# A change to a kernel

A Trainium2 kernel in raw Bass for eight cores. Each change is traced through the code before it is run; then its result is given, and at the end why.

## The inputs

From the reference program:

~~~python
D_MODEL = 1024
BATCH = 8
SEQ = 8192
DEPTH = 2
DEC_BATCH = 8
DEC_SEQ = 64
PAST_LEN = 4096
CHUNK = 64
N_AB_LAYERS = (DEPTH + 1) // 2
N_C_LAYERS = DEPTH // 2
D_REC = D_MODEL // 2
REC_HEADS = 8
REC_BLOCK = D_REC // REC_HEADS
REC_CONV = 4
LRU_C = 8.0
D_CONV = D_MODEL // 2
CONV_WIDTH = 31
N_HEADS = 16
N_KV = 4
GROUP = N_HEADS // N_KV
HEAD_DIM = 64
WINDOW = 128
WIN_CHUNKS = WINDOW // CHUNK
D_FF = ((8 * D_MODEL // 3 + 255) // 256) * 256
ALPHA = (2 * DEPTH) ** 0.25
BETA = (8 * DEPTH) ** -0.25
LN_EPS = 1e-5
NEG_INF = -1e30
D_IN_AB = 2 * D_REC + 2 * D_CONV
D_Q = N_HEADS * HEAD_DIM
D_KV = N_KV * HEAD_DIM
kernel_name = 'hybrid_rglru_conformer_swa_step'
def setup_inputs(seed: int = 0) -> dict:
    key = jax.random.key(seed)
    ks = iter(jax.random.split(key, 40))
    def nrm(shape, scale):
        return scale * jax.random.normal(next(ks), shape, jnp.float32)
    win_rows = min(WINDOW, PAST_LEN)
    ua = jax.random.uniform(next(ks), (N_AB_LAYERS, D_REC), jnp.float32, 0.9, 0.999)
    sig = ua ** (1.0 / LRU_C)
    rec_lambda = jnp.log(sig) - jnp.log1p(-sig)
    w_qk = nrm((N_C_LAYERS, D_MODEL, D_Q + D_KV), D_MODEL ** -0.5)
    w_v = nrm((N_C_LAYERS, D_MODEL, D_KV), BETA * D_MODEL ** -0.5)
    return {
        'x_prompt': nrm((BATCH, SEQ, D_MODEL), 1.0),
        'x_sample': nrm((DEC_BATCH, DEC_SEQ, D_MODEL), 1.0),
        'state_rec_h': nrm((N_AB_LAYERS, DEC_BATCH, D_REC), 0.5),
        'state_rec_conv': nrm((N_AB_LAYERS, DEC_BATCH, REC_CONV - 1, D_REC), 1.0),
        'state_cf_conv': nrm((N_AB_LAYERS, DEC_BATCH, CONV_WIDTH - 1, D_CONV), 1.0),
        'cache_k': nrm((N_C_LAYERS, DEC_BATCH, win_rows, N_KV, HEAD_DIM), 1.0),
        'cache_v': nrm((N_C_LAYERS, DEC_BATCH, win_rows, N_KV, HEAD_DIM), BETA),
        'w_in_ab': nrm((N_AB_LAYERS, D_MODEL, D_IN_AB), D_MODEL ** -0.5),
        'rec_conv_w': nrm((N_AB_LAYERS, REC_CONV, D_REC), REC_CONV ** -0.5),
        'rec_conv_b': nrm((N_AB_LAYERS, D_REC), 0.02),
        'rec_gate_a_w': nrm((N_AB_LAYERS, REC_HEADS, REC_BLOCK, REC_BLOCK), REC_BLOCK ** -0.5),
        'rec_gate_a_b': nrm((N_AB_LAYERS, D_REC), 0.02),
        'rec_gate_x_w': nrm((N_AB_LAYERS, REC_HEADS, REC_BLOCK, REC_BLOCK), REC_BLOCK ** -0.5),
        'rec_gate_x_b': nrm((N_AB_LAYERS, D_REC), 0.02),
        'rec_lambda': rec_lambda,
        'cf_conv_w': nrm((N_AB_LAYERS, CONV_WIDTH, D_CONV), CONV_WIDTH ** -0.5),
        'cf_conv_b': nrm((N_AB_LAYERS, D_CONV), 0.02),
        'cf_norm_g': 1.0 + nrm((N_AB_LAYERS, D_CONV), 0.02),
        'cf_norm_b': nrm((N_AB_LAYERS, D_CONV), 0.02),
        'w_out_ab': nrm((N_AB_LAYERS, D_REC + D_CONV, D_MODEL), BETA * (D_REC + D_CONV) ** -0.5),
        'w_qkv': jnp.concatenate([w_qk, w_v], axis=-1),
        'attn_sinks': nrm((N_C_LAYERS, N_HEADS), 0.5),
        'w_out_c': nrm((N_C_LAYERS, D_Q, D_MODEL), BETA * D_Q ** -0.5),
        'ln_mix_g': 1.0 + nrm((DEPTH, D_MODEL), 0.02),
        'ln_mix_b': nrm((DEPTH, D_MODEL), 0.02),
        'w_ff_gate': nrm((DEPTH, D_MODEL, D_FF), BETA * D_MODEL ** -0.5),
        'w_ff_up': nrm((DEPTH, D_MODEL, D_FF), BETA * D_MODEL ** -0.5),
        'w_ff_down': nrm((DEPTH, D_FF, D_MODEL), BETA * D_FF ** -0.5),
        'ln_ff_g': 1.0 + nrm((DEPTH, D_MODEL), 0.02),
        'ln_ff_b': nrm((DEPTH, D_MODEL), 0.02),
    }
~~~

## The kernel

This version passes the check below. Parts that the changes do not touch are left out, as marked.

~~~python
import contextlib
import numpy as np
import concourse.bass as bass
import concourse.mybir as mybir
from concourse.bass_utils import run_bass_kernel_spmd
F32 = mybir.dt.float32
BF16 = mybir.dt.bfloat16
AF = mybir.ActivationFunctionType
ALU = mybir.AluOpType
AX = mybir.AxisListType
D = 1024
SEQ = 8192
NCORE = 8
DEC = 64
# ... lines 15 to 22 left out
SB_BASE = 16512
# ... lines 24 to 33 left out
C_RCW, C_RCB, C_GAB, C_GXB, C_LAM, C_CFB, C_CFG, C_CFBE, C_LNG, C_LNB = 0, 16, 20, 24, 28, 32, 36, 40, 44, 76
NCOL = 108
class Op:
    __slots__ = ("eng", "fn", "waits", "semkey", "seq", "needs_inc", "value", "is_dma")
class Prog:
# ... lines 39 to 49 left out
    def region(self, ap):
# ... lines 51 to 63 left out
        p1 = p0 + pat[0][1]
# ... lines 65 to 89 left out
    def _deps(self, op, reads, writes):
        deps = []
        for kind, aps in (("w", writes), ("r", reads)):
            for ap in aps:
                key, p0, p1, lo, hi = self.region(ap)
# ... lines 95 to 121 left out
    def _add_waits(self, op, deps):
        w = self.waited[op.eng]
        for rop, kind in deps:
# ... lines 125 to 133 left out
            op.waits.append(rop)
# ... lines 135 to 145 left out
    def dma(self, q, sem, fn, reads=(), writes=()):
        if self.dry:
            return None
        o = Op()
        o.eng, o.fn, o.waits, o.semkey, o.is_dma = q, fn, [], "dma:" + sem, True
        o.seq = self.semseq.get(sem, 0)
        self.semseq[sem] = o.seq + 1
        o.needs_inc, o.value = True, 16 * (o.seq + 1)
        deps = self._deps(o, reads, writes)
        prev = self.lastdma.get(sem)
        if prev is not None:
            deps.append((prev, "raw"))
        self.lastdma[sem] = o
        self._add_waits(o, deps)
        self.ops[q].append(o)
        return o
    def wait_all(self, eng, oplist):
# ... lines 163 to 169 left out
        self.ops[eng].append(o)
    def emit(self):
# ... lines 172 to 180 left out
        with contextlib.ExitStack() as es:
            sems = {}
            for e in self.ENGS:
                sems[e] = es.enter_context(nc.semaphore("s_" + e))
            for s in self.semseq:
                sems["dma:" + s] = es.enter_context(nc.semaphore("d_" + s))
            block = es.enter_context(nc.Block())
            def run(ename):
                def body(eng):
                    for o in self.ops[ename]:
                        for w in o.waits:
                            eng.wait_ge(sems[w.semkey], w.value)
                        if o.fn is None:
# ... lines 194 to 204 left out
            block.sync(run("sp"))
class Clock:
    def __init__(self):
        self.now = 0.0
# ... lines 209 to 211 left out
    def at(self, dt, fn, tag=None):
        self.due.append((self.now + dt, self.n, tag, fn))
        self.n += 1
# ... lines 215 to 224 left out
    def adv(self, dt):
        self.now += dt
        if self.depth == 0:
            self._run(lambda d: d[0] <= self.now)
    def flush(self, tag=None):
        assert self.depth == 0
        tags = [d for d in self.due if tag is None or d[2] == tag]
        if tags:
            last = max(d[0] for d in tags)
            self._run(lambda d: d[0] <= last)
            if any(tag is None or d[2] == tag for d in self.due):
# ... lines 236 to 238 left out
def _build(n_tiles, seq, order):
    nc = bass.Bass("TRN2", target_bir_lowering=False)
    P = Prog(nc, dry=order is None)
    ck = Clock()
    def din(name, shape, dt=F32):
        return nc.dram_tensor(name, list(shape), dt, kind="ExternalInput").ap()
    def dout(name, shape, dt=F32):
        return nc.dram_tensor(name, list(shape), dt, kind="ExternalOutput").ap()
    x_d = din("x", [seq, D])
    xs_d = din("xs", [DEC, D])
# ... lines 249 to 252 left out
    ones_d = din("ones", [128, 128])
    dist_d = din("dist", [128, 256])
    pcol_d = din("pcol", [128, NCOL])
    lntab_d = din("lntab", [4, 128, 2 * D])
    gates_d = din("gates", [128, 8 * 128])
    sinkb_d = din("sinkb", [128, NHEAD])
    st_rc_d = din("st_rc", [128, 12])
# ... lines 260 to 263 left out
    ck_d = din("ck", [128, 256])
    cv_d = din("cv", [128, 256])
    y_d = dout("y", [seq, D])
    ys_d = dout("ys", [DEC, D])
# ... lines 268 to 273 left out
    roc_d = nc.dram_tensor("roc_d", [n_tiles + 1, 128, 8 * 512], BF16, kind="Internal").ap()
    cur = [SB_BASE]
    def sb(name, shape, dt):
        esz = mybir.dt.size(dt)
        n = 1
        for s in shape[1:]:
            n *= s
        off = (cur[0] + 63) // 64 * 64
        cur[0] = off + n * esz
        assert cur[0] <= SB_END, (name, cur[0])
        t = nc.alloc_sbuf_tensor_at(name, list(shape), dt, offset=off)
        P.sbuf_addr[t.name] = off
        return t
# ... lines 287 to 289 left out
    pcol = sb("pcolt", [128, NCOL], F32)
    hcol = sb("hcolt", [128, 8], F32)
    sinkb = sb("sinkbt", [128, NHEAD], F32)
    negsink = sb("negsink", [128, NHEAD], F32)
    cpv = sb("cpv", [128, 8], F32)
    epsb = sb("epsb", [128, 1], F32)
    oneb = sb("oneb", [128, 1], F32)
    sm = sb("sm", [128, 256], F32)
# ... lines 298 to 316 stand in the diff
    s_hT = sb("s_hT", [128, NJ, DEC], BF16)
    s_qT = sb("s_qT", [128, 8, DEC], BF16)
    s_kT = sb("s_kT", [128, 2, 128 + DEC], BF16)
    s_vb = sb("s_vb", [128, 2, 256], BF16)
    s_sg = sb("s_sg", [128, 2, DEC], F32)
    cur[0] = BASE
# ... lines 323 to 340 stand in the diff
        o.gy = sb(tag + "gy", [128, 4, n], F32)
        xc = [sb(f"{tag}xc{c}", [128, n], F32) for c in range(3)]
        o.xc = [xc[c % 3] for c in range(4)]
        if n == 512:
            o.rr = [sb(f"{tag}rr{c}", [128, n], F32) for c in range(4)]
            o.ii = [sb(f"{tag}ii{c}", [128, n], F32) for c in range(4)]
        else:
            o.rr = [dist[:, c * n:(c + 1) * n] for c in range(4)]
            o.ii = [sm[:, c * n:(c + 1) * n] for c in range(4)]
# ... lines 350 to 363 stand in the diff
            self.ids, self.i = list(ids), 0
        def next(self):
            b = ps[self.ids[self.i % len(self.ids)]]
            self.i += 1
            return b
    def mm(out, lhsT, rhs, start, stop):
        P.op("pe", lambda e: e.matmul(out, lhsT, rhs, start=start, stop=stop), [lhsT, rhs], [out], start=start)
    def tr(out, in_, n):
        idn = ident[0:n, 0:n]
        P.op("pe", lambda e: e.transpose(out, in_, idn), [in_, idn], [out])
# ... lines 374 to 376 left out
    def act(out, in_, func, bias=None, scale=None, accum=None):
        rd = [in_]
        kw = {}
        if bias is not None:
            kw["bias"] = bias
            if not isinstance(bias, float):
                rd.append(bias)
        if scale is not None:
            kw["scale"] = scale
            if not isinstance(scale, float):
                rd.append(scale)
        wr = [out]
        if accum is not None:
            kw["accum_out"] = accum
            wr.append(accum)
        P.op("act", lambda e: e.activation(out, in_, func, **kw), rd, wr)
    def tt_op(eng, out, a, b, op):
        P.op(eng, lambda e: e.tensor_tensor(out, a, b, op), [a, b], [out])
    def ts_op(eng, out, a, s1, s2, op0, op1=None):
        rd = [a] + [s for s in (s1, s2) if s is not None and not isinstance(s, float)]
        if op1 is None:
            P.op(eng, lambda e: e.tensor_scalar(out, a, s1, None, op0), rd, [out])
        else:
            P.op(eng, lambda e: e.tensor_scalar(out, a, s1, s2, op0, op1), rd, [out])
    def stt(out, a, s, b, op0, op1):
        rd = [a, b] + ([] if isinstance(s, float) else [s])
        P.op("dve", lambda e: e.scalar_tensor_tensor(out, a, s, b, op0, op1), rd, [out])
    def recip(ap):
        P.op("dve", lambda e: e.reciprocal(ap, ap), [ap], [ap])
    def cp(eng, out, in_):
        if eng == "act":
            act(out, in_, AF.Copy)
        else:
            P.op(eng, lambda e: e.tensor_copy(out, in_), [in_], [out])
    def mset(ap, v):
        P.op("pool", lambda e: e.memset(ap, v), [], [ap])
    def dma(q, sem, out, in_):
        return P.dma(q, sem, lambda e: e.dma_start(out=out, in_=in_), [in_], [out])
# ... lines 415 to 418 left out
    def pump():
        if order is None:
            return
        base = min([len(seq_rec)] + list(held.values()))
        lim = min(base + RING - 1, len(order) - 1)
        while nload[0] <= lim:
            g = nload[0]
            dma("sp", f"ring{g % RING}", ring[g % RING][:, :], tape16[order[g]])
            nload[0] += 1
    def take(pids):
        p0 = len(seq_rec)
        for i, pid in enumerate(pids):
            held[pid] = p0 + i
            seq_rec.append(pid)
        if order is None:
            while nload[0] < len(seq_rec):
                g = nload[0]
                dma("sp", f"ring{g % RING}", ring[g % RING][:, :], tape16[seq_rec[g]])
                nload[0] += 1
        else:
            assert order[p0:p0 + len(pids)] == list(pids)
            assert len(seq_rec) - min(held.values()) <= RING
            pump()
        return [ring[(p0 + i) % RING] for i in range(len(pids))]
    def drop(pid):
        del held[pid]
        pump()
    dma("sp", "c0", pcol[:, :], pcol_d)
    dma("sp", "c1", ident[:, :], ident_d)
    for nb in range(4):
        dma("pool", f"x{nb}", axnb[nb][:, :], x_d[nb * 128:(nb + 1) * 128, :])
    for i in range(4):
        dma("pool", f"w{i}", win[:, i, :], res32[i])
# ... lines 452 to 465 stand in the diff
            dma("pool", f"v{i}", toep[:, i, :], toep32[i])
        ts_op("dve", win[:, 2, :], win[:, 2, :], 0.5, None, ALU.mult)
        ts_op("dve", negsink[:, :], sinkb[:, :], -1.0, None, ALU.mult)
        ts_op("dve", hcol[:, :], pcol[:, C_GAB:C_GAB + 8], 0.5, None, ALU.mult)
        lam = pcol[:, C_LAM:C_LAM + 4]
        s_abs, s_y, s_z, s_z2, s_p, s_m = (sm[:, 4 * i:4 * i + 4] for i in range(6))
        ts_op("dve", s_m, lam, -1.0, None, ALU.mult)
        tt_op("dve", s_abs, lam, s_m, ALU.max)
        act(s_y, s_abs, AF.Exp, scale=-1.0)
        ts_op("dve", s_z, s_y, 2.0, None, ALU.add)
        recip(s_z)
        tt_op("dve", s_z, s_z, s_y, ALU.mult)
        tt_op("dve", s_z2, s_z, s_z, ALU.mult)
        ts_op("dve", s_p, s_z2, 1.0 / 9.0, 1.0 / 7.0, ALU.mult, ALU.add)
        for cst in (1.0 / 5.0, 1.0 / 3.0, 1.0):
            tt_op("dve", s_p, s_p, s_z2, ALU.mult)
            ts_op("dve", s_p, s_p, cst, None, ALU.add)
        tt_op("dve", s_p, s_p, s_z, ALU.mult)
        ts_op("dve", s_m, s_m, 0.0, None, ALU.max)
        stt(s_p, s_p, 2.0, s_m, ALU.mult, ALU.add)
        ts_op("dve", cpv[:, 0:4], s_p, -4.0, None, ALU.mult)
        ts_op("dve", cpv[:, 4:8], s_p, -8.0, None, ALU.mult)
    nconv = [0]
    def convert(n):
        for _ in range(n):
# ... lines 491 to 494 left out
            dma("pool", f"cv{i % 12}", tape16[i], tape32[i])
    def x_load(ab, nb, src):
        pt = min(ab.n, 128)
        dma("pool", f"x{nb}", axnb[nb][0:pt, :], src[nb * 128:nb * 128 + pt, :])
    def x_tr(ab, nb, banks):
        pt = min(ab.n, 128)
        tbb = banks.next()[:, :].bitcast(BF16)
        for kc in range(8):
            trb(tbb[:, kc * 128:kc * 128 + pt], axnb[nb][0:pt, kc * 128:(kc + 1) * 128], pt)
        cp("dve" if nb % 2 else "act", ab.xT[:, :, nb * 128:nb * 128 + pt],
           tbb[:, :].rearrange("p (c q) -> p c q", q=128)[:, :, 0:pt])
    def dtr(out, in_):
        P.op("dve", lambda e: e.transpose(out, in_), [in_], [out])
    def head(ab, t, is_last, oi, banks):
# ... lines 509 to 530 stand in the diff
            for kc in range(8):
                mm(b2[:, 0:n], wv[2][:, kc, c * 128:(c + 1) * 128], ab.xT[:, kc, 0:n], kc == 0, kc == 7)
            act(sg[:, 0:n], b1[:, 0:n], AF.Tanh, scale=0.5)
            stt(gt[:, 0:n], sg[:, 0:n], 1.0, b2[:, 0:n], ALU.add, ALU.mult)
            if is_last:
                stt(ab.g32[:, c, :], sg[:, n - 30:n], 1.0, b2[:, n - 30:n], ALU.add, ALU.mult)
            dtr(ab.gT[:, c, 1:1 + nbl, :].rearrange("p b c -> p (b c)"), gt[:, 0:n])
        def gates(c):
            b1, b2 = banks.next(), banks.next()
            mm(b1[:, 0:n], gatesb[:, c, :], ab.xcb[c][:, 0:n], True, True)
            mm(b2[:, 0:n], gatesb[:, 4 + c, :], ab.xcb[c][:, 0:n], True, True)
            rr, ii, a2 = ab.rr[c], ab.ii[c], ab.a2[c]
            act(rr[:, 0:n], b1[:, 0:n], AF.Tanh, bias=hcol[:, c:c + 1], scale=0.5)
            act(ii[:, 0:n], b2[:, 0:n], AF.Tanh, bias=hcol[:, 4 + c:5 + c], scale=0.5)
            act(a2[:, 0:n], rr[:, 0:n], AF.Exp, bias=cpv[:, 4 + c:5 + c], scale=cpv[:, 4 + c:5 + c])
            act(rr[:, 0:n], rr[:, 0:n], AF.Exp, bias=cpv[:, c:c + 1], scale=cpv[:, c:c + 1])
            ts_op("pool", a2[:, 0:n], a2[:, 0:n], 1.0, 0.0, ALU.min, ALU.max)
            stt(ii[:, 0:n], ii[:, 0:n], 1.0, ab.xc[c][:, 0:n], ALU.add, ALU.mult)
        def yr(c):
            b = banks.next()
            for kc in range(8):
                mm(b[:, 0:n], wv[3][:, kc, c * 128:(c + 1) * 128], ab.xT[:, kc, 0:n], kc == 0, kc == 7)
            act(ab.gy[:, c, 0:n], b[:, 0:n], AF.Gelu_apprx_tanh)
        def root(c):
            act(ab.a2[c][:, 0:n], ab.a2[c][:, 0:n], AF.Sqrt, bias=oneb[:, :], scale=-1.0)
        def rec(c):
            rr, ii, a2 = ab.rr[c], ab.ii[c], ab.a2[c]
            stt(a2[:, 0:n], ii[:, 0:n], 0.5, a2[:, 0:n], ALU.mult, ALU.mult)
            hi_, da_, du_, h0_ = ii[:, 0:n], rr[:, 0:n], a2[:, 0:n], ab.h[:, c:c + 1]
            P.op("dve", lambda e, hi_=hi_, da_=da_, du_=du_, h0_=h0_: e.tensor_tensor_scan(hi_, da_, du_, h0_, ALU.mult, ALU.add),
                 [da_, du_, h0_], [hi_])
            cp("dve", ab.h[:, c:c + 1], ii[:, n - 1:n])
            tt_op("pool", rob[:, c, 0:n], ii[:, 0:n], ab.gy[:, c, 0:n], ALU.mult)
        def conv(c):
            v = toep[:, c, :].rearrange("p (h g n) -> p h g n", h=2, n=128)
            b = banks.next()
            for g in range(32):
                o_ = b[:, g * nbl:(g + 1) * nbl]
                mm(o_, v[:, 0, g, :], ab.gT[:, c, 1:1 + nbl, g], True, False)
# ... lines 570 to 583 stand in the diff
            tt_op("dve", var, mean, mean, ALU.mult)
            stt(var, s2[:, 0:n], 1.0 / 512.0, var, ALU.mult, ALU.subtract)
        def varroot():
            act(var, var, AF.Sqrt, bias=epsb[:, :])
# ... lines 588 to 612 stand in the diff
            for c in range(4):
                tr(b[0:30, c * 128:(c + 1) * 128], ab.g32[:, c, 0:30], 128)
            cp("dve", outb[2][0:30, :], b[0:30, :])
            final_ops.append(dma("sp", "so2", ocf_d[oi], outb[2][0:30, :]))
        J.ab, J.t = ab, t
        J.xr, J.glu, J.gates, J.yr, J.root, J.rec, J.conv, J.stats = xr, glu, gates, yr, root, rec, conv, stats
        J.moments, J.varroot, J.norm, J.silu, J.store_ro, J.outs = moments, varroot, norm, silu, store_ro, outs
        J.is_last = is_last
        return J
    def ctx_of(t, n, oi):
        o = Obj()
        o.t, o.n, o.oi = t, n, oi
        o.pt = min(n, 128)
        o.nb = (n + 127) // 128
# ... lines 627 to 636 left out
    def ln_stats(cx, nb, pb, slot):
        pt = cx.pt
        for half in range(2):
            xs_ = cx.res[0:pt, nb, half * 512:(half + 1) * 512]
            stt(xs_, xs_, ALPHA, pb[half][0:pt, :], ALU.mult, ALU.add)
        for half in range(2):
            o_ = smv[0:pt, slot, 6 * half:6 + 6 * half]
            i_ = cx.res[0:pt, nb, half * 512:(half + 1) * 512]
            P.op("dve", lambda e, o_=o_, i_=i_: e.bn_stats(o_, i_), [i_], [o_])
        stat, mv = smv[0:pt, slot, 0:12], smv[0:pt, slot, 12:14]
        P.op("dve", lambda e: e.bn_aggr(mv, stat), [stat], [mv])
    xnb_no = [0]
    ln_busy = [0.0]
    def ln_tail(cx, blocks, slot, li, tab, dst, tag, ydst):
        pt, k = cx.pt, len(blocks)
        rs, nmr = smv[0:pt, slot:slot + k, 14:15], smv[0:pt, slot:slot + k, 15:16]
        def s1():
# ... lines 654 to 661 stand in the diff
            rs1, nmr1 = smv[0:pt, slot + i, 14:15], smv[0:pt, slot + i, 15:16]
            xb_ = xnb[xnb_no[0] % 2]
            xnb_no[0] += 1
            def s2(nb=nb, row=row, rs1=rs1, nmr1=nmr1, xb_=xb_):
                if ydst is None:
                    act(xb_[0:pt, :], row, AF.Identity, bias=nmr1, scale=rs1)
                    ts_op("pool", row, row, rs1, nmr1, ALU.mult, ALU.add)
                    tt_op("pool", row, row, tab[0:pt, 0:D], ALU.mult)
                    tt_op("pool", row, row, tab[0:pt, D:2 * D], ALU.add)
                else:
                    act(row, row, AF.Identity, bias=nmr1, scale=rs1)
                    tt_op("pool", row, row, tab[0:pt, 0:D], ALU.mult)
                    tt_op("pool", row, row, tab[0:pt, D:2 * D], ALU.add)
                    final_ops.append(dma("pool", f"yo{nb}" if cx.n == 512 else "yos", ydst[nb * 128:nb * 128 + pt, :], row))
                if nb == cx.nb - 1 and cx.next_tab is not None:
                    dma("pool", "lnt%d" % cx.next_tab[0], lnt[cx.next_tab[0]][:, :], lntab_d[cx.next_tab[1]])
            def s3(nb=nb, xb_=xb_):
                gcol = pcol[:, C_LNG + 8 * li:C_LNG + 8 * li + 8]
                bcol = pcol[:, C_LNB + 8 * li:C_LNB + 8 * li + 8]
                tbb = lnbanks.next()[:, :].bitcast(BF16)
                for kc in range(8):
                    trb(tbb[:, kc * 128:kc * 128 + pt], xb_[0:pt, kc * 128:(kc + 1) * 128], pt)
                ck.adv(0.45)
                for kc in range(8):
                    o_ = dst[:, kc, nb * 128:nb * 128 + pt]
                    i_ = tbb[:, kc * 128:kc * 128 + pt]
                    if kc < 6:
# ... lines 689 to 697 stand in the diff
        batch = li % 2 == 0
        last_cx, last_nb = cxs[-1], cxs[-1].nb - 1
        for cx in cxs:
            yd = None if ydst is None else ydst(cx)
            base = ln_slots(cx.nb)
            for nb in range(cx.nb):
                pt = cx.pt
                pb = [dbanks.next(), dbanks.next()]
                fin = cx is last_cx and nb == last_nb
                for k in range(nk):
                    for half in range(2):
                        mm(pb[half][0:pt, :], src(cx, k)[:, nb * 128:nb * 128 + pt], wrhs(slots, k, half), k == 0, k == nk - 1)
                    if k % 4 == 3 or k == nk - 1:
                        ck.adv(0.216 * 2 * (k % 4 + 1))
# ... lines 712 to 714 left out
                ln_stats(cx, nb, pb, base + nb)
                if not batch:
                    ln_tail(cx, [nb], base + nb, li, lnt[tabs], dst(cx), tag, yd)
            if batch:
                ln_tail(cx, list(range(cx.nb)), base, li, lnt[tabs], dst(cx), tag, yd)
    def proj_out(cxs, base, src, li, tabs, dst, tag):
        pids = list(range(base, base + 4))
# ... lines 722 to 727 left out
    def ffn_gu(cxs, layer, src, tanh):
        pg = PC_GU0 if layer == 0 else PC_GU1
        for j in range(NJ):
# ... lines 731 to 733 left out
            for cx in cxs:
# ... lines 735 to 741 left out
                s_ = sgt[j % 2][:, 0:n] if n == 512 else cx.sg[:, j % 2, :]
                for kc in range(8):
                    mm(og, v[:, 0, kc, :], src(cx)[:, kc, 0:n], kc == 0, kc == 7)
                if n == 512:
                    ck.adv(1.73)
                    if tanh:
                        act(s_, og, AF.Tanh, scale=0.5)
                        stt(s_, s_, 1.0, og, ALU.add, ALU.mult)
                    else:
                        act(s_, og, AF.Silu)
                for kc in range(8):
                    mm(ou, v[:, 1, kc, :], src(cx)[:, kc, 0:n], kc == 0, kc == 7)
                ck.adv(1.73 if n == 512 else 0.5)
                if n != 512:
                    if tanh:
                        act(s_, og, AF.Tanh, scale=0.5)
                        stt(s_, s_, 1.0, og, ALU.add, ALU.mult)
                    else:
                        act(s_, og, AF.Silu)
                if tanh:
                    stt(cx.hT[:, j, 0:n], ou, 0.5, s_, ALU.mult, ALU.mult)
                else:
                    tt_op("dve", cx.hT[:, j, 0:n], s_, ou, ALU.mult)
            drop(pg + j)
    def ffn_down(cxs, layer, tabs, dst, tag, ydst=None):
        pd = PC_WD0 if layer == 0 else PC_WD1
        pids = list(range(pd, pd + 11))
# ... lines 769 to 774 left out
    def qkv(cxs, src):
        for q2 in range(4):
            v = take([PC_Q + q2])[0][:, :].rearrange("p (k n) -> p k n", n=256)
            for cx in cxs:
                for c2 in range(2):
                    b = dbanks.next()
                    for kc in range(8):
                        mm(b[:, 0:cx.n], v[:, kc, c2 * 128:(c2 + 1) * 128], src(cx)[:, kc, 0:cx.n], kc == 0, kc == 7)
                    ck.adv(1.73 if cx.n == 512 else 0.3)
                    act(cx.qT[:, q2 * 2 + c2, 0:cx.n], b[:, 0:cx.n], AF.Identity, scale=0.125)
# ... lines 785 to 787 left out
        for cx in cxs:
            for c in range(2):
                b = dbanks.next()
                for kc in range(8):
                    mm(b[:, 0:cx.n], v[:, kc, c * 128:(c + 1) * 128], src(cx)[:, kc, 0:cx.n], kc == 0, kc == 7)
                ck.adv(1.73 if cx.n == 512 else 0.3)
                cp("dve", cx.kT[:, c, 128:128 + cx.n], b[:, 0:cx.n])
        for cx in cxs:
            for nb in range(cx.nb):
                pt = cx.pt
                b = dbanks.next()
                need_k = cx.last and nb == cx.nb - 1
                for kc in range(8):
                    mm(b[0:pt, 256:512], src(cx)[:, kc, nb * 128:nb * 128 + pt], v2[:, kc, :], kc == 0, kc == 7)
                if need_k:
                    for kc in range(8):
                        mm(b[0:pt, 0:256], src(cx)[:, kc, nb * 128:nb * 128 + pt], v[:, kc, :], kc == 0, kc == 7)
                ck.adv(0.9)
                act(cx.vbuf[0:pt, 1 + nb, :], b[0:pt, 256:512], AF.Copy)
                if need_k:
                    kvo = sgt[0]
                    cp("dve", kvo[0:pt, :], b[0:pt, :])
                    r0 = 128 - pt
                    final_ops.append(dma("sp", "so3", ok_d[cx.oi][r0:128, :], kvo[0:pt, 0:256]))
                    final_ops.append(dma("sp", "so4", ov_d[cx.oi][r0:128, :], kvo[0:pt, 256:512]))
        drop(PC_KV)
        drop(PC_KV + 1)
    sbanks, tbanks, obank = Banks([4, 5]), Banks([6]), ps[7]
    unit_no = [0]
# ... lines 817 to 824 stand in the diff
        blocks = [(qb * 128, 128, qb), (qb * 128 + 128, QN, qb + 1)]
        d0 = 0
        if cx.first and qb == 0:
            blocks = blocks[1:]
            d0 = 128
        ks = blocks[0][0]
        nk = sum(b[1] for b in blocks)
        mx = smA[0:QN, par, 0:8]
# ... lines 833 to 835 left out
        def s_job(hp):
            bb = [sbanks.next(), sbanks.next()]
            for hh in range(2):
                pr = slice(hh * 64, hh * 64 + 64)
                mm(bb[hh][0:QN, 0:nk], cx.qT[pr, 4 * hg + hp, qb * 128:qb * 128 + QN], cx.kT[pr, hg, ks:ks + nk], True, True)
            ck.adv(0.12)
            for hh in range(2):
                l = hh * 4 + hp
                stt(sbb[0:QN, l, 0:nk], dist[0:QN, d0:d0 + nk], -SLOPES[hg * 8 + l], bb[hh][0:QN, 0:nk], ALU.mult, ALU.add)
        def m_job():
            sin_ = sbb[0:QN, :, 0:nk]
            P.op("dve", lambda e: e.tensor_reduce(mx, sin_, AX.X, ALU.max), [sin_], [mx])
            stt(negm, mx, -1.0, negsink[0:QN, hg * 8:hg * 8 + 8], ALU.mult, ALU.min)
            tt_op("dve", se, negm, sinkb[0:QN, hg * 8:hg * 8 + 8], ALU.add)
        def e_job(hp):
            if hp == 0:
                act(se, se, AF.Exp)
            for l in (hp, hp + 4):
                act(pbf[0:QN, l, 0:nk], sbb[0:QN, l, 0:nk], AF.Exp, bias=smA[0:QN, par, 8 + l:9 + l],
                    accum=smA[0:QN, par, 24 + l:25 + l])
        def r_job():
            tt_op("dve", se, se, rsum, ALU.add)
            recip(se)
        def t_job(h2):
# ... lines 860 to 864 left out
            ck.adv(0.45)
            full = all(b[1] == 128 for b in blocks) and QN == 128 and len(blocks) == 2
            if full:
                cp("act", pT[h2][:, :, :].rearrange("p a q -> p (a q)"), tb[:, :])
            else:
                tv = tb[:, :].rearrange("p (i b q) -> p i b q", b=2, q=128)
                pv = pT[h2][:, :, :].rearrange("p (i b) q -> p i b q", b=2)
                for bi, (kcol, kn, vblk) in enumerate(blocks):
                    cp("act", pv[0:kn, :, bi, 0:QN], tv[0:kn, :, bi, 0:QN])
        def v_job(h2):
            for i, l in enumerate((2 * h2, 2 * h2 + 4, 2 * h2 + 1, 2 * h2 + 5)):
                kv = 2 * hg + l // 4
                for bi, (kcol, kn, vblk) in enumerate(blocks):
                    mm(obank[0:QN, l * 64:(l + 1) * 64], pT[h2][0:kn, 2 * i + bi, 0:QN],
                       cx.vbuf[0:kn, vblk, kv * 64:kv * 64 + 64], bi == 0, bi == len(blocks) - 1)
            ck.adv(0.25)
        def o_job():
            rden = se.unsqueeze(2).broadcast_to([QN, 8, 64])
            tt_op("dve", otok[0:QN, hg * 512:(hg + 1) * 512].rearrange("p (h d) -> p h d", d=64),
                  obank[0:QN, :].rearrange("p (h d) -> p h d", d=64), rden, ALU.mult)
        def x_job():
            tb = tbanks.next()[:, :].bitcast(BF16)
            for oc in range(8):
# ... lines 888 to 898 stand in the diff
    def x_src(i):
# ... lines 900 to 963 stand in the diff
        cx.res = resb[t % 3]
        cx.xz, cx.xy, cx.hT, cx.qT, cx.kT, cx.vbuf = xTb[0], xTb[1], hT, qT, kT, vbuf
        cx.first, cx.last = t == 0, t == n_tiles - 1
        cxs.append(cx)
    cs = ctx_of(n_tiles, DEC, 1)
    cs.first, cs.last = False, True
    cs.res, cs.xz, cs.xy, cs.hT, cs.qT, cs.kT, cs.vbuf, cs.sg = s_res, s_xz, s_xy, s_hT, s_qT, s_kT, s_vb, s_sg
    ride = min(2, n_tiles - 1)
    def group(t):
        return [cxs[t]] + ([cs] if t == ride else [])
    def load_res(t):
        for nb in range(4):
            dma("sp", f"r{nb}", cxs[t].res[:, nb, :], x_d[t * 512 + nb * 128:t * 512 + (nb + 1) * 128, :])
        if t == ride:
            dma("sp", "c2", cs.res[0:DEC, 0, :], xs_d)
    def load_roc(t):
        dma("sp", "rl", qT[:, :, :].rearrange("p c n -> p (c n)"), roc_d[t])
        if t == ride:
            dma("sp", "c3", cs.qT[:, :, :], roc_d[n_tiles].rearrange("p (c n) -> p c n", n=512)[:, :, 0:DEC])
# ... lines 983 to 985 left out
        for cx in g:
            cx.next_tab = None
        g[-1].next_tab = nt
    def projA(t):
        g = group(t)
        tabs_next(g, (0, 1))
        proj_out(g, PC_WOUT, lambda c, k: c.qT[:, k, :], 0, 0, xz, f"a{t}")
    def projC(t):
        g = group(t)
        tabs_next(g, None if t == n_tiles - 2 else (1, 3))
        proj_out(g, PC_WOC, lambda c, k: c.qT[:, k, :], 2, 1, xz, f"c{t}")
    def down0(t):
        g = group(t)
        tabs_next(g, (0, 0) if t < n_tiles - 1 else None)
        ffn_down(g, 0, 0, xy, f"f{t}")
    def down1(t):
        g = group(t)
        tabs_next(g, (1, 2) if t < n_tiles - 2 else None)
        ffn_down(g, 1, 1, lambda c: None, f"y{t}", lambda c: ys_d if c.oi else y_d[c.t * 512:(c.t + 1) * 512, :])
    def gu0(t):
        ck.flush(f"a{t}")
        ffn_gu(group(t), 0, xz, True)
    def gu1(t, tanh=False):
        ck.flush(f"c{t}")
        ffn_gu(group(t), 1, xz, tanh)
    def qkv_(t):
        ck.flush(f"f{t}")
        qkv(group(t), xy)
    def att(t):
        attention(group(t), 10.5, f"at{t}")
    def kv_shift():
        cp("pool", kT[:, :, 0:128], kT[:, :, 512:640])
        cp("pool", vbuf[:, 0, :], vbuf[:, 4, :])
    dma("sp", "c2", dist[:, :], dist_d)
    dma("pool", "lnt0", lnt[0][:, :], lntab_d[0])
    load_roc(0)
    load_res(0)
    dma("pool", "lnt1", lnt[1][:, :], lntab_d[2])
    mset(kT[:, :, 0:128], 0.0)
    mset(vbuf[:, 0, :], 0.0)
    dma("pool", "sk", cs.kT[:, :, 0:128], st_kT_d.rearrange("p (c k) -> p c k", k=128))
    dma("pool", "sv", cs.vbuf[:, 0, :], st_v_d)
    final_ops.append(dma("sp", "so5", ok_d[1][0:64, :], ck_d[64:128, :]))
    final_ops.append(dma("sp", "so6", ov_d[1][0:64, :], cv_d[64:128, :]))
# ... lines 1030 to 1036 left out
    end = n_tiles - 1
    for t in range(end):
        att(t)
        gu0(t + 1)
        ck.flush(f"at{t}")
        if t > 0:
            ck.flush(f"y{t - 1}")
# ... lines 1044 to 1054 left out
        else:
# ... lines 1056 to 1061 left out
            ck.flush(f"at{t + 1}")
# ... lines 1063 to 1066 left out
    ck.flush()
    P.wait_all("sp", final_ops + list(P.lastdma.values()))
    P.wait_all("act", final_ops)
    if order is not None:
        P.emit()
    return nc, seq_rec
def build_program(n_tiles=SEQ // 512, seq=SEQ):
    _, order = _build(n_tiles, seq, None)
    nc, order2 = _build(n_tiles, seq, list(order))
    assert order2 == order
    return nc
def _pieces(inp):
    f = np.float32
    tape = np.zeros((NPIECE, 128, PIECE), f)
    res = np.zeros((4, 128, 4096), f)
# ... lines 1082 to 1085 left out
    for g, c0 in enumerate((0, 1536, 1024, 512)):
        res[g] = kmajor(w_in, c0, 512).reshape(128, 4096)
# ... lines 1088 to 1122 left out
def _shared_inputs(inp):
# ... lines 1124 to 1136 left out
    pcol = np.zeros((128, NCOL), f)
# ... lines 1138 to 1163 left out
def _core_inputs(inp, b, seq):
# ... lines 1165 to 1175 left out
    ck = inp["cache_k"][0, b]
# ... lines 1177 to 1183 left out
def run(inp, ncores=NCORE, seq=SEQ):
# ... lines 1185 to 1195 left out
    res = run_bass_kernel_spmd(nc, in_maps, core_ids=list(range(ncores)))
# ... lines 1197 to 1211 left out
~~~

## The check

Each version is built for the chip and then run in the instruction-level simulator with its race detector on. The run must end, and the outputs must be finite and agree with the reference within bounds. A version can fail by a data race, a semaphore race, a deadlock, NaN or inf, wrong values, a read of memory that it has not written, or a refusal by the build. The simulator fills memory that was never written with NaN and refuses most reads of bytes that still belong to an earlier tile.

## Change 1, to the kernel above

~~~diff
--- before.py
+++ after.py
@@ -298,19 +298,21 @@
     smA = sb("smA", [128, 2, 32], F32)
     BASE = cur[0]
     ring = [sb(f"ring{s}", [128, PIECE], BF16) for s in range(RING)]
-    resb = [sb(f"res{i}", [128, 4, D], F32) for i in range(3)]
+    TOEP = cur[0]
+    resb = [sb("res0", [128, 4, D], F32)]
     xTb = [sb(f"xT{i}", [128, 8, 512], BF16) for i in range(2)]
+    qT = sb("qT", [128, 8, 512], BF16)
+    lnt = [sb(f"lnt{i}", [128, 2 * D], F32) for i in range(2)]
+    xnb = [sb(f"xnb{i}", [128, D], BF16) for i in range(2)]
+    sgt = [sb(f"sgt{i}", [128, 512], F32) for i in range(2)]
     hT = sb("hT", [128, NJ, 512], BF16)
-    qT = sb("qT", [128, 8, 512], BF16)
+    resb += [sb(f"res{i}", [128, 4, D], F32) for i in (1, 2)]
     kT = sb("kT", [128, 2, 640], BF16)
     vbuf = sb("vbuf", [128, 5, 256], BF16)
-    lnt = [sb(f"lnt{i}", [128, 2 * D], F32) for i in range(2)]
     sbb = sb("sbb", [128, 8, 256], F32)
     pbf = sb("pbf", [128, 8, 256], BF16)
     pT = [sb(f"pT{i}", [128, 8, 128], BF16) for i in range(2)]
     otok = sb("otok", [128, D], BF16)
-    xnb = [sb(f"xnb{i}", [128, D], BF16) for i in range(2)]
-    sgt = [sb(f"sgt{i}", [128, 512], F32) for i in range(2)]
     s_res = sb("s_res", [128, 1, D], F32)
     s_xz = sb("s_xz", [128, 8, DEC], BF16)
     s_xy = sb("s_xy", [128, 8, DEC], BF16)
@@ -323,18 +325,24 @@
     win = sb("win", [128, 4, 4096], BF16)
     axT = sb("axT", [128, 8, 512], BF16)
     axnb = [sb(f"axnb{i}", [128, D], BF16) for i in range(4)]
-    asg = [sb(f"asg{i}", [128, 512], F32) for i in range(2)]
+    assert cur[0] <= TOEP
+    cur[0] = TOEP
     toep = sb("toep", [128, 4, 8192], BF16)
     gatesb = sb("gatesb", [128, 8, 128], BF16)
     ones = sb("onest", [128, 128], F32)
+    asg = sb("asg", [128, 512], F32)
     gtmp = sb("gtmp", [128, 512], BF16)
     rob = sb("rob", [128, 4, 512], BF16)
     cnb = sb("cnb", [128, 4, 512], BF16)
-    def abufs(tag, n, xT_):
+    sqb = sb("sqb", [128, 4, 512], F32)
+    ccb = [sb("ccb0", [128, 4, 512], F32)]
+    ALIAS = cur[0]
+    ccb.append(sb("ccb1", [128, 4, 512], F32))
+    def abufs(tag, n):
         o = Obj()
         o.n = n
-        o.xT = xT_ if xT_ is not None else sb(tag + "xT", [128, 8, n], BF16)
-        o.xr = sb(tag + "xr_buf", [128, 4, 3 + n], F32)
+        o.xr = [sb(f"{tag}xr{c}", [128, 3 + n], F32) for c in range(2)]
+        o.rh = sb(tag + "rh", [128, 4, 3], F32)
         o.gT = sb(tag + "gT", [128, 4, 1 + n // 32, 32], BF16)
         o.g32 = sb(tag + "g32", [128, 4, 30], F32)
         o.h = sb(tag + "hstate", [128, 4], F32)
@@ -350,14 +358,18 @@
         o.a2 = [sb(f"{tag}a2{c}", [128, n], F32) for c in range(4)]
         xcb = [sb(f"{tag}xcb{c}", [128, n], BF16) for c in range(3)]
         o.xcb = [xcb[c % 3] for c in range(4)]
-        o.cc = sb(tag + "cc", [128, 4, n], F32)
-        sq = sb(f"{tag}sq", [128, n], F32)
-        o.sq = [sq, sq]
         o.mean = sb(tag + "mean", [128, n], F32)
         o.var = sb(tag + "var", [128, n], F32)
         return o
-    AP_ = abufs("p_", 512, axT)
-    AS_ = abufs("s_", DEC, None)
+    AP_ = abufs("p_", 512)
+    AP_.xT = axT
+    P1_END = cur[0]
+    cur[0] = ALIAS
+    AS_ = abufs("s_", DEC)
+    AS_.xT = cnb[:, 0, :].rearrange("p (k n) -> p k n", n=DEC)
+    AS_.cc = sb("s_cc", [128, 4, DEC], F32)
+    assert cur[0] <= ALIAS + 8192
+    cur[0] = P1_END
     ps = [nc.alloc_psum_tensor(f"ps{i}", [128, 512], F32) for i in range(8)]
     class Banks:
         def __init__(self, ids):
@@ -452,14 +464,14 @@
         if i == 0:
             mset(epsb[:, :], LN_EPS)
             mset(oneb[:, :], 1.0)
-            mset(AP_.xr[:, :, 0:3], 0.0)
+            mset(AP_.rh[:, :, :], 0.0)
             mset(AP_.gT[:, :, 0, :], 0.0)
             mset(AP_.h[:, :], 0.0)
     cp("dve", identb[:, :], ident[:, :])
     def late_consts():
         dma("sp", "c3", sinkb[:, :], sinkb_d)
         dma("sp", "c4", ones[:, :], ones_d)
-        gst = AP_.cc[:, 0:2, :].rearrange("p a b -> p (a b)")
+        gst = ccb[0][:, 0:2, :].rearrange("p a b -> p (a b)")
         dma("sp", "c5", gst, gates_d)
         cp("pool", gatesb[:, :, :].rearrange("p a b -> p (a b)"), gst)
         for i in range(4):
@@ -509,22 +521,25 @@
         n, nbl = ab.n, ab.n // 32
         wv = [win[:, i, :].rearrange("p (k n) -> p k n", n=512) for i in range(4)]
         s1, s2 = ps[6], ps[7]
+        cc = ccb[t % 2] if n == 512 else ab.cc
         J = Obj()
         def xr(c):
             b = banks.next()
             for kc in range(8):
                 mm(b[:, 0:n], wv[0][:, kc, c * 128:(c + 1) * 128], ab.xT[:, kc, 0:n], kc == 0, kc == 7)
-            act(ab.xr[:, c, 3:3 + n], b[:, 0:n], AF.Copy)
+            xr_ = ab.xr[c % 2]
+            cp("dve", xr_[:, 0:3], ab.rh[:, c, :])
+            act(xr_[:, 3:3 + n], b[:, 0:n], AF.Copy)
             w = lambda k: pcol[:, C_RCW + 4 * c + k:C_RCW + 4 * c + k + 1]
             xc = ab.xc[c]
-            ts_op("dve", xc[:, 0:n], ab.xr[:, c, 0:n], w(0), pcol[:, C_RCB + c:C_RCB + c + 1], ALU.mult, ALU.add)
+            ts_op("dve", xc[:, 0:n], xr_[:, 0:n], w(0), pcol[:, C_RCB + c:C_RCB + c + 1], ALU.mult, ALU.add)
             for k in range(1, 4):
-                stt(xc[:, 0:n], ab.xr[:, c, k:k + n], w(k), xc[:, 0:n], ALU.mult, ALU.add)
+                stt(xc[:, 0:n], xr_[:, k:k + n], w(k), xc[:, 0:n], ALU.mult, ALU.add)
             cp("pool", ab.xcb[c][:, 0:n], xc[:, 0:n])
-            cp("pool", ab.xr[:, c, 0:3], ab.xr[:, c, n:n + 3])
+            cp("pool", ab.rh[:, c, :], xr_[:, n:n + 3])
         def glu(c):
             b1, b2 = banks.next(), banks.next()
-            sg = asg[c % 2]
+            sg = asg
             gt = gtmp
             for kc in range(8):
                 mm(b1[:, 0:n], wv[1][:, kc, c * 128:(c + 1) * 128], ab.xT[:, kc, 0:n], kc == 0, kc == 7)
@@ -570,14 +585,14 @@
                 mm(o_, v[:, 1, g, :], ab.gT[:, c, 0:nbl, g], False, True)
             if ab.n == 512:
                 cp("pool", ab.gT[:, c, 0, :], ab.gT[:, c, nbl, :])
-            cc_ = ab.cc[:, c, 0:n]
+            cc_ = cc[:, c, 0:n]
             dtr(cc_.rearrange("p (b t) -> p b t", t=32), b[:, 0:n].rearrange("p (g b) -> p b g", b=nbl))
             bcol = pcol[:, C_CFB + c:C_CFB + c + 1]
-            act(ab.sq[c % 2][:, 0:n], cc_, AF.Square, bias=bcol)
-            ts_op("pool", cc_, cc_, bcol, None, ALU.add)
+            act(sqb[:, c, 0:n], cc_, AF.Square, bias=bcol)
+            act(cc_, cc_, AF.Identity, bias=bcol)
         def stats(c):
-            mm(s1[:, 0:n], ones[:, :], ab.cc[:, c, 0:n], c == 0, c == 3)
-            mm(s2[:, 0:n], ones[:, :], ab.sq[c % 2][:, 0:n], c == 0, c == 3)
+            mm(s1[:, 0:n], ones[:, :], cc[:, c, 0:n], c == 0, c == 3)
+            mm(s2[:, 0:n], ones[:, :], sqb[:, c, 0:n], c == 0, c == 3)
         mean, var = ab.mean[:, 0:n], ab.var[:, 0:n]
         def moments():
             ts_op("dve", mean, s1[:, 0:n], 1.0 / 512.0, None, ALU.mult)
@@ -588,25 +603,25 @@
         def norm():
             recip(var)
             for c in range(4):
-                cc_ = ab.cc[:, c, 0:n]
+                cc_ = cc[:, c, 0:n]
                 tt_op("pool", cc_, cc_, mean, ALU.subtract)
                 tt_op("dve", cc_, cc_, var, ALU.mult)
         def silu():
             for c in range(4):
-                act(cnb[:, c, 0:n], ab.cc[:, c, 0:n], AF.Silu, bias=pcol[:, C_CFBE + c:C_CFBE + c + 1],
+                act(cnb[:, c, 0:n], cc[:, c, 0:n], AF.Silu, bias=pcol[:, C_CFBE + c:C_CFBE + c + 1],
                     scale=pcol[:, C_CFG + c:C_CFG + c + 1])
             dma("sp", "roc1", roc_d[t].rearrange("p (c n) -> p c n", n=512)[:, 4:8, 0:n], cnb[:, :, 0:n])
         def store_ro():
             dma("sp", "roc0", roc_d[t].rearrange("p (c n) -> p c n", n=512)[:, 0:4, 0:n], rob[:, :, 0:n])
         def outs():
-            outb = [AP_.mean, AP_.var, asg[0]] if oi == 0 else [AP_.cc[:, 0, :], AP_.cc[:, 1, :], AP_.cc[:, 2, :]]
+            outb = [AP_.a2[0], AP_.a2[1], AP_.a2[2]] if oi == 0 else [AP_.mean, AP_.var, sqb[:, 3, :]]
             b = banks.next()
             tr(b[0:4, 0:128], ab.h[:, 0:4], 128)
             cp("dve", outb[0][0:4, 0:128], b[0:4, 0:128])
             final_ops.append(dma("sp", "so0", oh_d[oi], outb[0][0:4, 0:128]))
             b = banks.next()
             for c in range(4):
-                tr(b[0:3, c * 128:(c + 1) * 128], ab.xr[:, c, 0:3], 128)
+                tr(b[0:3, c * 128:(c + 1) * 128], ab.rh[:, c, :], 128)
             cp("dve", outb[1][0:3, :], b[0:3, :])
             final_ops.append(dma("sp", "so1", orc_d[oi], outb[1][0:3, :]))
             b = banks.next()
@@ -654,8 +669,8 @@
             act(rs, smv[0:pt, slot:slot + k, 13:14], AF.Sqrt, bias=epsb[0:pt, :])
             recip(rs)
             stt(nmr, smv[0:pt, slot:slot + k, 12:13], -1.0, rs, ALU.mult, ALU.mult)
-        lead = max(3.3, ln_busy[0] - ck.now)
-        ln_busy[0] = ck.now + lead + 2.6 * k
+        lead = max(4.5, ln_busy[0] - ck.now)
+        ln_busy[0] = ck.now + lead + 3.0 * k
         ck.at(lead, s1, tag)
         for i, nb in enumerate(blocks):
             row = cx.res[0:pt, nb, :]
@@ -689,9 +704,9 @@
                         ts_op("dve", o_, i_, gcol[:, kc:kc + 1], bcol[:, kc:kc + 1], ALU.mult, ALU.add)
                     else:
                         act(o_, i_, AF.Identity, bias=bcol[:, kc:kc + 1], scale=gcol[:, kc:kc + 1])
-            ck.at(lead + 1.1 + 2.6 * i, s2, tag)
+            ck.at(lead + 2.5 + 3.0 * i, s2, tag)
             if ydst is None:
-                ck.at(lead + 3.4 + 2.6 * i, s3, tag)
+                ck.at(lead + 6.5 + 3.0 * i, s3, tag)
     dbanks = Banks([0, 1, 2, 3])
     def proj(cxs, pids, nk, src, wrhs, drops, li, tabs, dst, tag, ydst=None):
         slots = take(pids)
@@ -817,8 +832,8 @@
     def attention(cxs, period, tag):
         units = [(cx, qb, hg) for cx in cxs for qb in range(cx.nb) for hg in range(2)]
         for i, (cx, qb, hg) in enumerate(units):
-            attn_unit(cx, qb, hg, period * i, period / 11.0, tag)
-    def attn_unit(cx, qb, hg, t0, f, tag):
+            attn_unit(cx, qb, hg, period * i, period / 11.0, tag, i == len(units) - 1)
+    def attn_unit(cx, qb, hg, t0, f, tag, final):
         QN = cx.pt
         par = unit_no[0] % 2
         unit_no[0] += 1
@@ -888,11 +903,11 @@
                 trb(tb[:, oc * 128:oc * 128 + QN], otok[0:QN, oc * 128:(oc + 1) * 128], QN)
             ck.adv(0.45)
             cp("dve", cx.qT[:, :, qb * 128:qb * 128 + QN], tb[:, :].rearrange("p (c q) -> p c q", q=128)[:, :, 0:QN])
-        plan = [(0.0, s_job, 0), (1.4, s_job, 1), (2.8, s_job, 2), (4.2, s_job, 3), (4.6, m_job, None),
-                (8.6, e_job, 0), (9.4, e_job, 1), (10.2, e_job, 2), (11.0, e_job, 3), (12.0, t_job, 0),
-                (12.6, r_job, None), (13.8, t_job, 1), (14.2, v_job, 0), (16.0, v_job, 1), (16.5, o_job, None)]
+        plan = [(0.0, s_job, 0), (1.6, s_job, 1), (3.2, s_job, 2), (4.8, s_job, 3), (5.4, m_job, None),
+                (8.8, e_job, 0), (9.6, e_job, 1), (10.4, e_job, 2), (11.2, e_job, 3), (12.4, t_job, 0),
+                (12.6, r_job, None), (15.4, t_job, 1), (15.6, v_job, 0), (18.2, v_job, 1), (18.6, o_job, None)]
         if hg == 1:
-            plan.append((18.8, x_job, None))
+            plan.append((21.0 if final else 26.0, x_job, None))
         for dt, fn, a in plan:
             ck.at(t0 + dt * f, fn if a is None else (lambda fn=fn, a=a: fn(a)), tag)
     abank = Banks([0, 1, 2, 3, 4, 5])
@@ -900,64 +915,69 @@
         return xs_d if i == n_tiles else x_d[i * 512:(i + 1) * 512, :]
     late_consts()
     def sample_init():
-        dma("sp", "c2", AS_.xr[:, :, 0:3], st_rc_d.rearrange("p (c k) -> p c k", k=3))
+        dma("sp", "c2", AS_.rh[:, :, :], st_rc_d.rearrange("p (c k) -> p c k", k=3))
         dma("sp", "c3", AS_.h[:, :], st_h_d)
         dma("pool", "scf", gtmp[:, 0:128], st_cf_d)
         for c in range(4):
             dtr(AS_.gT[:, c, 0, :], gtmp[:, c * 32:(c + 1) * 32])
     per = -(-NPIECE // max(1, n_tiles - 1))
-    items = [head(AP_ if i < n_tiles else AS_, i, i >= n_tiles - 1, 0 if i < n_tiles else 1, abank)
-             for i in range(n_tiles + 1)]
+    order1 = [0, n_tiles] + list(range(1, n_tiles))
+    items = [head(AP_ if t < n_tiles else AS_, t, t >= n_tiles - 1, 0 if t < n_tiles else 1, abank) for t in order1]
     M = n_tiles + 1
     for nb in range(4):
         x_tr(AP_, nb, abank)
-    for i in range(M + 2):
+    for i in range(M + 1):
         cur_ = items[i] if i < M else None
-        p1 = items[i - 1] if 0 < i <= M else None
-        p2 = items[i - 2] if 1 < i else None
+        p1 = items[i - 1] if i > 0 else None
+        p2 = items[i - 2] if i > 1 else None
         nx = items[i + 1] if i + 1 < M else None
         if nx is not None:
             for nb in range(max(1, nx.ab.n // 128)):
-                x_load(nx.ab, nb, x_src(i + 1))
+                x_load(nx.ab, nb, x_src(nx.t))
         if i > 0:
             convert(per)
-        if i == n_tiles:
+        if i == 1:
             sample_init()
         if cur_:
             for c in range(3):
                 cur_.xr(c)
-        if p2:
-            p2.silu()
         for c in range(4):
             if p1:
                 p1.rec(c)
-                if c > 0:
-                    p1.stats(c - 1)
                 p1.conv(c)
             if cur_:
                 cur_.glu(c)
-            if cur_:
                 cur_.gates(c)
                 if c == 0:
                     cur_.xr(3)
+            if p2 and c == 1:
+                p2.norm()
         if p1:
             p1.store_ro()
-            p1.stats(3)
-            p1.moments()
         if cur_:
             for c in range(4):
                 cur_.yr(c)
-            if nx is not None:
-                for nb in range(max(1, nx.ab.n // 128)):
-                    x_tr(nx.ab, nb, abank)
+        else:
+            pump()
+        if p2:
+            p2.silu()
+        if nx is not None:
+            for nb in range(max(1, nx.ab.n // 128)):
+                x_tr(nx.ab, nb, abank)
+        if p1:
+            for c in range(4):
+                p1.stats(c)
+            p1.moments()
+        if cur_:
             for c in range(4):
                 cur_.root(c)
         if p1:
             p1.varroot()
-            p1.norm()
             if p1.is_last:
                 p1.outs()
     convert(NPIECE)
+    items[-1].norm()
+    items[-1].silu()
     cxs = []
     for t in range(n_tiles):
         cx = ctx_of(t, 512, 0)
~~~

### Trace

1. Hunks in order.
- The first reorders SBUF from `TOEP = cur[0]`: `res0`, `xT`, `qT`, `lnt`, `xnb`, `sgt`, `hT`, then `res1`, `res2` and the rest.
- The second puts `toep` and the later phase-1 buffers at `TOEP`, makes `asg` single, and adds `sqb`, `ccb0`, `ALIAS` and `ccb1`. `o.xr` becomes two buffers plus `rh`.
- The third drops per-context `cc` and `sq`. `AS_` is allocated from `ALIAS`, with `AS_.xT` inside `cnb` and its own `s_cc`.
- Constants: the carry init goes to `rh`, and gate staging uses `ccb[0]`.
- `head`: `cc = ccb[t % 2]` for full tiles; `xr` rotates two buffers; `conv` squares into `sqb[:, c]` and adds the bias on ACT; `norm`, `silu` and `outs` follow the new names.
- `ln_tail` and the attention plan get new delays.
- The main loop: order is tile 0, the sample, then tiles 1..15. `norm` and `silu` move one trip later, `stats` moves after the loop over `c`, and a `pump()` is added on the last trip.

2. Does phase 1 still fit? The buffers from `toep` to `ccb1` take 65536+2048+512+2048+1024+4096+4096+8192+16384 = 103936 bytes. The `AP_` set takes 2112+2112+64+4352+512+64+8192 = 17408, then 6144+8192+8192+8192+3072+4096 = 37888, so 55296. Together that is 159232 above `TOEP`. The overlay below `TOEP` needs 32768+8192+8192 = 49152 bytes, which the new assert compares with the ring. `SB_BASE` is 16512, and the small tables add roughly 4 KiB. The total lies close to 229376 (224 KiB). `RING`, `PIECE`, `SB_END` and some small tables are left out, so the last bytes cannot be formed. Nothing printed shows an overflow.

3. Is the `AS_` overlay inside its assert? Offsets from `ALIAS`, 64-byte aligned because `ccb0` ends aligned:
- xr0 0..268, xr1 320..588, rh 640..688, gT 704..1472, g32 1472..1952, h 1984..2000.
- gy 2048..3072, xc 3072..3840, a2 3840..4864, xcb 4864..5248.
- mean 5248..5504, var 5504..5760, `s_cc` 5760..6784.

`rr` and `ii` use `dist` and `sm`, 64 columns for each of four. The end, 6784, is under 8192, so the assert holds. The same bytes are `ccb[1]`, whose plane c covers 2048c..2048c+2048. Any tile with odd t may therefore collide with sample data that is still live.

4. Trip i=0: `cur_` is tile 0 and `nx` is the sample. `x_tr` writes `AS_.xT`, 8 by 64 elements inside `cnb[:, 0, :]` (512 elements). No `silu` has written `cnb` yet. Trip i=1: `sample_init()` fills `AS_.rh`, `AS_.h` and `AS_.gT[:, c, 0, :]` before the sample's `xr`, and the state is read later by `rec` and `conv`. `p1` is tile 0 with t % 2 = 0, so its `conv` writes `ccb[0]`. `ccb[1]` is untouched, and the sample inputs are intact.

5. Trip i=2: `cur_` is tile 1, `p1` is the sample, `p2` is tile 0. Sample `conv(c)` writes `AS_.cc` at 5760..6784. Tile 0's `norm` at c == 1 uses `AP_.mean` and `AP_.var`, which still hold tile 0's moments. Then `silu` writes `cnb`; the sample's last read of `AS_.xT` was in trip i=1, issued earlier. Sample `stats` and `moments` write `AS_.mean` and `AS_.var`. Sample `outs` stages through `AP_.mean`, `AP_.var` and `sqb[:, 3, :]`, after tile 0's norm and after the sample's stats. Tile 1 moments are not computed until i=3. This trip is in order.

6. Trip i=3: `cur_` is tile 2, `p1` is tile 1, `p2` is the sample. Does the sample's normalised `cc` survive until `silu`? Issue order in the loop:
- c=0: tile 1 `conv(0)` writes `ccb[1]` plane 0, 0..2048. That covers sample state that is finished with, since `outs` ran at i=2.
- c=1: `conv(1)` writes 2048..4096, covering gy, xc and the first a2 buffer, all dead. Then `p2.norm()` reads mean and var and updates `s_cc` at 5248..6784, still intact.
- c=2: `conv(2)` runs `dtr(cc_...)` and `act(cc_, cc_, AF.Identity, bias=bcol)` on 4096..6144, hitting `s_cc` at 5760..6144.
- c=3: `conv(3)` writes 6144..8192, hitting `s_cc` at 6144..6784.
- Only after the loop comes `if p2: p2.silu()`, which reads `cc[:, c, 0:n]` of the sample, all 1024 bytes of `s_cc`.

So every byte that this `silu` reads has been replaced by tile 1's convolution output.

7. Could the dependency tracker save it? `P.sbuf_addr[t.name] = off` gives each tensor its address, and `_deps` works on regions from `self.region(ap)`. The tracker's inner lines are left out, but it handles operations in program order. Such a tracker makes the sample's `silu` wait for the last earlier writer, which is tile 1's `conv`. It orders the overwrite and cannot recover the lost data. The collision is thus semantic, not a race.

8. Are the wrong bytes finite, and do they reach an output? Tile 1's `conv` output with bias is finite. ACT applies Silu with the gain and beta columns, giving finite values in `cnb`. `dma("sp", "roc1", roc_d[t]...)` stores them in `roc_d[16]`, chunks 4..7. `load_roc` at `ride` reads that into `cs.qT`, `projA` multiplies it, and the result ends in `ys_d`. Half of the sample's mixing input is unnormalised convolution data from the prompt. That error is far from rounding, and it also reaches the sample's key/value outputs.

9. Remaining places. `xr` reads the carry `ab.rh[:, c, :]` before `cp("pool", ab.rh[:, c, :], xr_[:, n:n + 3])`, and each channel has its own slot. Tiles alternate `ccb` parity, so tile t's `norm` and `silu` on trip t+3 meet only tile t+1's `conv` in the other buffer. `sqb` gives each channel its own plane before the delayed `stats`. ACT's in-place bias add follows its Square of the same data. GpSimd touches no PSUM in the new lines.

10. The final trip, i=17: `pump()` loads ring slots over `win` and `axT`, whose last readers were issued at i=16. `convert(per)` has then run 17 times with `per` = ceil(NPIECE/15), so the tape is covered. `outs` for tile 15 uses `AP_.a2`, whose last reader, `rec`, is earlier. The last `norm` and `silu` follow. `gst` fits two planes of `ccb[0]`. The longer delays in `ln_tail` and the attention plan only move issue times; some of that clock and flush code is left out.

11. Weighing: the build probably fits, though narrowly, and the tracker orders the overlapping addresses. The overwrite in step 6 happens on every schedule, from `conv(2)` and `conv(3)` of tile 1 before the sample's `silu`. The forecast is that the run ends with finite outputs and that the sample outputs differ from the reference. A space refusal or a race is the lesser possibility.

Verdict before the run: it gives wrong values (chance of passing: 4 in 100).

### Result

The version read memory that it had not written, or went out of bounds.

~~~text
RuntimeError: Attempt to read data for sbuf tensor s_cc_157 (id: 120) accessed memory that's potentially conflicting with
  - ccb1_110 (line 284, 
~~~

## Trying a fix

Step 6 found it: in the message `s_cc_157` (id 120) is the sample's `s_cc`, read by `silu`; `ccb1_110` is the overlay, written by tile 1's `conv(2)` and `conv(3)`. The text is cut after line 284. `s_cc` must outlive those writes; `dist` is idle then.

~~~diff
--- before.py
+++ after.py
@@ -368,5 +368,5 @@
     AS_ = abufs("s_", DEC)
     AS_.xT = cnb[:, 0, :].rearrange("p (k n) -> p k n", n=DEC)
-    AS_.cc = sb("s_cc", [128, 4, DEC], F32)
+    AS_.cc = dist[:, :].rearrange("p (c n) -> p c n", n=DEC)
     assert cur[0] <= ALIAS + 8192
     cur[0] = P1_END
~~~

Plane c of the new `cc` is the sample's `rr[c]`, last read by `rec(c)`, which precedes `conv(c)`. The load of `dist` follows phase 1. Nothing grows: 256 fp32 columns hold four planes of 64. `mean` and `var` at 5248..5760 are last read by `norm`, before `conv(2)`. The remaining risks are a fault in left-out lines or one the first message hid; a pass is likely. Chance of passing: 86 in 100.

The patched version passed the check.

The run confirms that the sample's `cc`, once outside `ccb1`, survives to its last read; the patched version was not run on a chip. The message names neither `silu` nor `conv`; that they are the reader and the writer follows from the code's order. The patch cures the fault: it takes only the sample's `cc` out of the overlay and keeps the rest of the change. `sm` would also have room: its plane c holds `ii[c]`, whose readers in `rec(c)`, one of them on the pool queue, are issued before `conv(c)`.

## Why change 1 failed

The rule comes from the stated check and the message: most reads, through the old name, of bytes that now belong to another tensor are refused. Before the change each context had its own `o.cc = sb(tag + "cc", [128, 4, n], F32)`, so no tile's `conv` could reach the sample's values, wherever `silu` stood. By the code's order a chip would be harmed too: `silu` would consume tile 1's data and store it in `roc_d[n_tiles]` (not run).

The trace in hindsight. Step 6 found the real cause, and its offsets recount correctly. Step 1 is wrong that `silu` moves one trip later: it was `p2.silu()` before and stays so, and only its place in the trip changes, from before the loop over `c` to after it. Only `norm` moves by a trip. Step 9's "on trip t+3" does not hold for every tile: tile 0 is normalised on trip 2, beside the sample's `conv`, which writes `s_cc` inside `ccb[1]`, and tile 15 is normalised after the loop. Neither meets a write to its own buffer.

The error in the forecast is in steps 8 and 11. Step 8 asks only "Are the wrong bytes finite, and do they reach an output?" and follows them to `ys_d`, assuming that the simulator would carry the read through. The check says that it "refuses most reads of bytes that still belong to an earlier tile". Applied to the byte ranges of step 6, where the last write before `silu` went through the other tensor's name, that printed sentence gives a refusal before any output can be compared.

Step 7's remark that ordering cannot recover the data is sound about values, but it leaves the ownership of the bytes unasked. The narrow space of step 2 was no obstacle, since the run reached this read, and the patched version passed with the rest of the layout unchanged.

To carry over. When one named buffer is overlaid on another, here on half of a double buffer, list by byte range what is written through the other name up to the last read. If such a write covers bytes that the read takes, and no write through the buffer's own name follows it, expect this simulator to refuse the read before wrong values can appear in an output. Writes to other bytes of the overlay, such as `conv(0)` and `conv(1)` here, do no harm to that read.
